# A change to a kernel

A Trainium2 kernel in raw Bass. Each change is traced through the code before it is run; then its result is given, and at the end why.

## The inputs

From the reference program:

~~~python
D_MODEL = 1024
BATCH = 1
SEQ = 512
DEPTH = 1
N_MOD = 6
EPS = 1e-6
GM_CHUNK = 128
GM_HEAD = 128
GM_GROUPS = D_MODEL // GM_HEAD
GM_WIDTH = GM_GROUPS * GM_HEAD
SSM_INNER = 2 * D_MODEL
SSM_HEAD_DIM = 64
SSM_HEADS = SSM_INNER // SSM_HEAD_DIM
SSM_GROUPS = 8
SSM_STATE = 128
SSM_CONV = 4
SSM_CHUNK = 128
CONV_DIM = SSM_INNER + 2 * SSM_GROUPS * SSM_STATE
D_FF = 4 * D_MODEL
IN_SIZES = (GM_WIDTH, GM_WIDTH, SSM_INNER, CONV_DIM, SSM_HEADS, D_MODEL, D_MODEL)
IN_WIDTH = sum(IN_SIZES)
CHUNK = 64
D_MIX = D_MODEL
D_POOL = D_MIX // 2
POOL_WINDOWS = (2, 4, 8, 16)
N_POOL_GROUPS = len(POOL_WINDOWS)
POOL_GROUP = D_POOL // N_POOL_GROUPS
D_RWKV = D_MIX - D_POOL
RWKV_HEAD = 64
N_RWKV_HEADS = D_RWKV // RWKV_HEAD
DECAY_LORA = 64
AAA_LORA = 64
D_SHIFT = 3 * D_RWKV + DECAY_LORA + AAA_LORA
D_IN = 2 * D_POOL + D_SHIFT + D_RWKV
NORM_EPS = 1e-6
GN_EPS = 64e-5
_drawn_inputs = setup_inputs
def setup_inputs(seed=0):
    out = dict(first_inputs(seed))
    for name, value in second_inputs(seed + 1).items():
        if name != "x":
            out[name + "_2"] = value
    return out
def setup_inputs(seed=0):
    import zlib
    import numpy as np
    out = dict(_drawn_inputs(seed))
    spreads = {}
    factors = {'b_mod': 2.683,
     'gm_norm_w': 8.0,
     'gm_bs': 3.859,
     'conv_b': 8.0,
     'd_skip': 5.315,
     'ssm_norm_w': 5.3,
     'pool_scale_2': 3.527,
     'a0_2': 3.133,
     'k_k_2': 6.323,
     'gn_gain_2': 3.035,
     'gn_bias_2': 7.32}
    for name, (base, spread) in spreads.items():
        noise = np.random.default_rng([zlib.crc32(name.encode()), seed]).standard_normal(out[name].shape)
        drawn = base * np.exp(spread * noise) if base else spread * noise
        out[name] = jnp.asarray(drawn.astype(out[name].dtype))
    for name, factor in factors.items():
        out[name] = (out[name] * factor).astype(out[name].dtype)
    return out
~~~

## The kernel

This version passes the check below. Parts that the changes do not touch are left out, as marked.

~~~python
from contextlib import ExitStack
import concourse.bass as bass
from concourse import mybir
F32 = mybir.dt.float32
F32R = mybir.dt.float32r
BF16 = mybir.dt.bfloat16
U8 = mybir.dt.uint8
ALU = mybir.AluOpType
ACTF = mybir.ActivationFunctionType
P = 128
EM05 = 0.6065306597126334
T = 512
NC = 4
D = 1024
KT = 8
# ... lines 16 to 18 left out
OFF = dict(u=0, v=1024, z=2048, x=4096, b=6144, c=7168, dt=8192, ga=8224, gb=9248)
OFF2 = dict(ua=0, ga=512, r=1024, k=1536, v=2048, lr=2560, gb=2688)
WINDOWS = [[("k", 0), ("r", 0), ("v", 0), ("gb", 0), ("ua", 0)],
           [("k", 1), ("r", 1), ("v", 1), ("ga", 0), ("gb", 1), ("ua", 1)],
           [("k", 2), ("r", 2), ("v", 2), ("ga", 1), ("gb", 2), ("ua", 2)],
           [("k", 3), ("r", 3), ("v", 3), ("ga", 2), ("gb", 3), ("ua", 3), ("ga", 3)]]
ORDER2 = [t for w in WINDOWS for t in w]
K7 = (0, 1, 2, 4, 5, 6, 3)
def build_program(nc, A, out, blocks):
# ... lines 28 to 32 left out
    def region(kb, *tensors):
        with ExitStack() as c:
            if kb:
                sb(f"pad_{tensors[0][0]}", [P, kb * 256], F32, c)
            return [sb(*t, c=c) for t in tensors]
    XT = sb("XT", [P, KT, T])
    ident = sb("ident", [P, P])
    ones = sb("ones", [P, P])
# ... lines 41 to 43 left out
    pcA = sb("pcA", [P, 128])
    pcB = sb("pcB", [P, 128])
    pcC = sb("pcC", [P, 64])
    modc = sb("modc", [P, 48])
    opc = sb("opc", [P, 16])
    small = sb("small", [P, 64])
    cact = sb("cact", [P, 8])
    raw = [sb(f"raw{i}", [P, KT, 128]) for i in range(3)]
    whi = [sb(f"whi{i}", [P, KT, 128], F32R) for i in range(3)]
    wlo = [sb(f"wlo{i}", [P, KT, 128], F32R) for i in range(3)]
    Hh = sb("Hh", [P, KT, T], F32R)
    Hl = sb("Hl", [P, KT, T], F32R)
    tmp = [sb(f"tmp{i}", [P, T]) for i in range(3)]
    acc = sb("acc", [P, T])
    rb = sb("rb", [P, T])
# ... lines 59 to 65 stand in the diff
        64, ("bsb", [P, KT, P]), ("dts", [P, 8, P]), ("bc", [P, 3, 32]),
        *((f"cfa{j}", [P, T]) for j in range(6)),
        *((f"xr{i}", [P, T + 3]) for i in range(2)),
        *((f"dec{i}", [P, T]) for i in range(2)),
        *((f"xdt{i}", [P, 256]) for i in range(2)),
        *((f"xd{i}", [P, 256]) for i in range(2)),
        *((f"xw{i}", [P, 256]) for i in range(2)),
        *((f"bn{i}", [P, 128]) for i in range(2)),
        ("yv", [P, NC, 256]), ("state", [P, 256]))
    CF = [stemps[0:6], cfb]
    xr, dec, xdt, xd, xw, bn = (stemps[6 + 2 * i:8 + 2 * i] for i in range(6))
    yv, state = stemps[18:20]
    wsT, wraw = region(74, ("wsT", [P, KT, P]), ("wraw", [P, KT, P]))
    GA, = region(82, ("GA", [P, KT, T]))
    GB, = region(32, ("GB", [P, KT, T]))
    R2h, R2l = region(48, ("R2h", [P, KT, T], F32R), ("R2l", [P, KT, T], F32R))
    YBh, YBl = region(0, ("YBh", [P, 16, T], F32R), ("YBl", [P, 16, T], F32R))
    mac = region(107, *((f"mac{i}", [P, P]) for i in range(2)))
    pr = region(64, *((f"pr{i}", [P, P]) for i in range(3)))
    xnat, xs = region(0, ("xnat", [P, NC, D]), ("xs", [P, NC, D]))
    wm = region(32, *((f"wm{i}", [P, KT, 256]) for i in range(4)))
    wm += region(73, *((f"wm{i}", [P, KT, 256]) for i in range(4, 8)))
    macc, = region(105, ("macc", [P, 256]))
    mrow, = region(68, ("mrow", [1, 1024]))
    names2 = [("KR0", [P, 2, T]), ("KR1", [P, 2, T]), ("bt0", [P, T]), ("bt1", [P, T]),
              ("kt0", [P, T]), ("kt1", [P, T]), ("VT", [P, T]), ("Vn", [P, T]), ("Bn", [P, T]), ("Kn", [P, T]),
              ("KA", [P, 4, 2, 2, 64]), ("QG", [P, 2, 4, 2, 64]), ("Pb", [P, 8, P]), ("Sb", [P, 8, P]),
              ("CS", [P, 9, 64]), ("Rp", [P, 8, 64])]
    names2 += [(n, [P, T]) for n in ("Ln", "Xx", "Tt", "AU", "RB", "RK", "Ww")]
    names2 += [(f"wk{i}", [P, T]) for i in range(5)]
    names2 += [("Y", [P, KT, T]), ("YT", [P, T]), ("GT", [P, T]), ("BO0", [P, T]), ("BO1", [P, T])]
    names2 += [(f"pad{i}", [P, T + 16]) for i in range(3)]
    names2 += [("LR", [P, T]), ("WU", [P, T]), ("PW", [P, T]), ("bd", [P, P]), ("fx0", [P, 32]), ("fx1", [P, 32]),
               ("rc", [P, 16]), ("omka", [P, 4]), ("mt", [P, P]), ("id64", [P, 64]), ("rs", [P, T])]
    names2 += [(f"msk{i}", [P, 64], U8) for i in range(9)]
    Z = {n[0]: t for n, t in zip(names2, region(0, *names2))}
# ... lines 102 to 106 left out
    OT, = region(0, ("OT", [P, 2, D]))
# ... lines 108 to 138 left out
    def cols(w, c0, n=128, k0=0, kt=KT):
        return w[k0 * 128:(k0 + kt) * 128, c0:c0 + n].rearrange("(k p) n -> p k n", p=P)
    W_IN, W_MOD, W2 = A["w_in"][0], A["w_mod"][0], A["w_in_2"][0]
    tiles, tile0 = [], {}
    def weight(name, *aps):
        tile0[name] = len(tiles)
        tiles.extend(aps)
    weight(("dt", 0), cols(W_IN, OFF["dt"]))
    for g in range(8):
        for j, c0 in enumerate((OFF["x"] + g * 256, OFF["x"] + g * 256 + 128, OFF["b"] + g * 128, OFF["c"] + g * 128)):
            weight(("cv", 4 * g + j), cols(W_IN, c0))
        for j in range(2):
            weight(("z", 2 * g + j), cols(W_IN, OFF["z"] + g * 256 + j * 128))
    for kind in ("v", "u", "ga", "gb"):
        for m in range(8):
            weight((kind, m), cols(W_IN, OFF[kind] + m * 128))
    for m in range(8):
        weight(("ba", m), cols(A["w_branch_gm"][0], m * 128))
    for m in range(8):
        weight(("b2", m), cols(A["w_branch_ssm"][0], m * 128, k0=8))
    for m in range(8):
        weight(("b1", m), cols(A["w_branch_ssm"][0], m * 128))
    for m in range(8):
        weight(("wo", m), cols(A["w_out"][0], m * 128))
    for f in range(2):
        for m in range(16):
            weight(("f1", 16 * f + m), cols(A["w_ff1"][0], (16 * f + m) * 128))
        for m in range(8):
            weight(("f2", 8 * f + m), cols(A["w_ff2"][0], m * 128, k0=16 * f), cols(A["w_ff2"][0], m * 128, k0=16 * f + 8))
    weight(("lr", 0), cols(W2, OFF2["lr"]))
    for n, m in ORDER2:
        weight((n + "2", m), cols(W2, OFF2[n] + m * 128))
    for m in range(8):
        weight(("o7", m), cols(A["w_out_2"][0], m * 128, kt=7))
    weight(("o8", 0), A["w_out_2"][0][7 * 128:8 * 128, :].rearrange("p (m n) -> p m n", n=P))
    NT = len(tiles)
    def last_tile(name):
        return tile0[name] + (2 if name[0] == "f2" else 1)
    N_PAR2 = 16 * 11
    N_BC, N_WS, N_W2 = N_PAR2 + 64, N_PAR2 + 80, N_PAR2 + 128
# ... lines 179 to 185 stand in the diff
    s_rx, s_xs, s_xt0 = sem("s_row_x"), sem("s_xs"), sem("s_xt0")
    s_cact, s_mrow, s_macc, s_mt = sem("s_cact"), sem("s_mrow"), sem("s_macc"), sem("s_mod_sum")
    s_modc, s_hb, s_xtt = sem("s_modc"), sem("s_hb"), sem("s_x_turned")
    s_mac, s_mtot, s_mcol = sem("s_mac"), sem("s_mtot"), sem("s_mcol")
    s_dtt, s_dtv, s_dta = sem("s_dt_turned"), sem("s_dt_dve"), sem("s_dt_act")
    s_cx, s_ca, s_c3, s_ct, s_F = sem("s_cx"), sem("s_ca"), sem("s_taps"), sem("s_tanh"), sem("s_F")
    s_seg, s_tr, s_cb, s_zt, s_yi = sem("s_seg"), sem("s_tr"), sem("s_cb"), sem("s_zt"), sem("s_yi")
    s_dec, s_bn, s_xdt, s_xw, s_M, s_st = (sem(n) for n in ("s_dec", "s_bn", "s_xdt", "s_xw", "s_M", "s_st"))
    s_yo, s_yz, s_ss, s_rs, s_yn, s_yt, s_yb = (sem(n) for n in ("s_yo", "s_yz", "s_ss", "s_rs", "s_yn", "s_yt", "s_yb"))
    s_vg, s_vt, s_v = sem("s_vg"), sem("s_v_turned"), sem("s_v")
    s_wt, s_wsT, s_vsq, s_vn = sem("s_ws_turned"), sem("s_wsT"), sem("s_vsq"), sem("s_vn")
    s_ug, s_sg, s_sgq, s_ya = sem("s_ug"), sem("s_sgu"), sem("s_sgu_q"), sem("s_ya")
    s_gate = sem("s_gate")
    s_ma, s_mb, s_mm = sem("s_mix_a"), sem("s_mix_b"), sem("s_mix")
    s_xt, s_sq, s_acc, s_sums, s_sqrt, s_rstd = (sem(n) for n in ("s_xt", "s_sq", "s_acc", "s_sums", "s_sqrt", "s_rstd"))
    s_diag, s_spread, s_nb = sem("s_diag"), sem("s_spread"), sem("s_nb")
    s_relu, s_f2 = sem("s_relu"), sem("s_relu2")
    s_hi, s_lo = sem("s_split_hi"), sem("s_split_lo")
    B_YA, B_B2, B_B1, B_MX, B_H2, B_FF, B_H3, B_Y = 8, 16, 24, 32, 40, 48, 80, 88
# ... lines 205 to 211 left out
    s_lw, s_ww, s_lx, s_xx = (sem(n) for n in ("s_lw", "s_ww", "s_lx", "s_xx"))
    s_q, s_qa, s_qd, s_p, s_pv, s_pe = (sem(n) for n in ("s_q", "s_q_act", "s_q_dve", "s_p", "s_p_act", "s_p_dve"))
    s_s, s_sc, s_sb, s_y, s_yc = (sem(n) for n in ("s_s", "s_sc", "s_sb", "s_y", "s_yc"))
    s_gm, s_gmd, s_gs, s_gn = (sem(n) for n in ("s_gm", "s_gmd", "s_gs", "s_gn"))
    s_gt, s_pu, s_pg, s_pm, s_py = (sem(n) for n in ("s_gt", "s_pool_u", "s_pool_g", "s_pool_m", "s_pool_y"))
    s_xo, s_xg = sem("s_xo"), sem("s_xg")
    s_ott, s_ot, s_out = sem("s_out_turned"), sem("s_ot"), [sem("s_out0"), sem("s_out1")]
    ring, freed_by = {}, [(s_pc, 5)] * 3
    def turn(name, sm, value, bank=None):
        b = len(ring) % 3 if bank is None else bank
        ring[name] = (BK[b], *freed_by[b])
        freed_by[b] = (sm, value)
    turn(("dt", 0), s_dta, 1)
    for q in range(32):
        g, j = divmod(q, 4)
# ... lines 227 to 250 stand in the diff
    for m in range(8):
        turn(("wo", m), s_xt, m + 1)
    turn(("sums", 0), s_sqrt, 1)
    turn(("spread", 0), s_nb, 8)
    for f in range(2):
        for m in range(16):
            turn(("f1", 16 * f + m), s_relu, 16 * f + m + 1)
        for m in range(8):
            turn(("f2", 8 * f + m), s_xt, 8 + 8 * f + m + 1)
    turn(("sums", 1), s_sqrt, 2)
    turn(("sums", 2), s_rstd, 3)
    turn(("spread", 1), s_nb, 16)
    turn(("spread", 2), s_xr, 1)
    padn, shiftn, nt2 = {("lr", 0): 1}, {("lr", 0): 1}, 0
    for f in range(4):
# ... lines 266 to 269 left out
    def turn2(name, sm, value):
        nonlocal nt2
        turn(name, sm, value, nt2 % 2)
        nt2 += 1
    turn2(("lr", 0), s_pad, 1)
    for f, window in enumerate(WINDOWS):
        turn(("dw", f), s_sgm, 2 * f + 1, 2)
        turn(("da", f), s_sgm, 2 * f + 2, 2)
        turn(("hk", f), s_ks, f + 1, 2)
        turn(("hv", f), s_bo, f + 1, 2)
        if f > 0:
            turn(("pm", f - 1), s_py, f, 2)
        for n, m in window:
            name = (n + "2", m)
            if n == "ga":
                turn2(name, s_pg, m + 1)
            elif n == "gb":
# ... lines 287 to 289 left out
    turn(("pm", 3), s_py, 4, 2)
    for m in range(8):
        turn2(("o7", m), s_xo, m + 1)
    for m in range(8):
        turn(("o8", m), s_xo, 8 + m + 1, m % 3)
    turn(("sums", 3), s_sqrt, 4, 2)
# ... lines 296 to 300 left out
        pads[("ua2", f)] = (2, (s_pu, f) if f else (s_m2, 16 + 3))
    def pad_of(name):
        return Z[f"pad{pads[name][0]}"]
    def pad_free(name):
        return pads[name][1]
    c3 = lambda ap: ap.rearrange("p (c t) -> p c t", c=NC)
    c8 = lambda ap: ap.rearrange("p (c t) -> p c t", c=8)
    two = lambda ap: ap.rearrange("p (a b t) -> p a b t", a=2, b=4)
    pair = lambda b: PS[:, b:b + 2, 0:256].rearrange("p a (b t) -> p a b t", b=4)
    h4 = lambda ap: ap.rearrange("p (h d) -> p h d", h=4)
    DT, AA, CU, NCU, EC, WE, EL, SC = (dts[:, i, :] for i in range(8))
    def sp_program(sp):
        def load(t):
            if t >= 3:
                sp.wait_ge(s_wlo, t - 2)
# ... lines 316 to 326 stand in the diff
            sp.dma_start(xnat[:, c, :], A["x"][0, c * 128:(c + 1) * 128, :]).then_inc(s_x, 16)
        for i in range(8):
            sp.dma_start(wm[i][:, :, :], cols(W_MOD, i * 256, 256)).then_inc(s_wm[i], 16)
        for t in range(3):
            load(t)
        for to, ap in fill2:
            sp.dma_start(to, ap).then_inc(s_par2, 16)
        sp.wait_ge(s_pc, 5)
        for i, name in enumerate(("dt_bias", "a_log", "d_skip")):
# ... lines 336 to 349 stand in the diff
                sp.dma_start(Z["WU"][64:128, :], A["a_up_2"][0]).then_inc(s_par2, 16)
                sp.dma_start(Z["PW"][:, :].rearrange("p (g d) -> p g d", g=4),
                             A["pool_w_2"][0].rearrange("g c d -> c g d")).then_inc(s_par2, 16)
        for c in range(NC):
            sp.wait_ge(s_ot, 2 * c + 2)
            sp.dma_start(out[0, c * 128:(c + 1) * 128, :], OT[:, c % 2, :]).then_inc(s_out[c % 2], 16)
        sp.wait_ge(s_out[0], 32)
        sp.wait_ge(s_out[1], 32)
    LEVELS = [1, 2, 4, 8, 16, 32]
    N_C0 = 16 + 3 + 4 + 2 + 4 + 9 + 2
    N_BD = N_C0 + 3
    N_MSK = N_BD + 6 * 6 + 3 * 3
    def pool_program(pool):
        pool.memset(ident[:, :], 0.0).then_inc(s_const, 1)
        pool.wait_ge(s_const, 1)
        pool.affine_select(out=ident[:, :], in_=ident[:, :], compare_op=ALU.not_equal, fill=1.0, base=0,
                           pattern=[[-1, P]], channel_multiplier=1).then_inc(s_const, 1)
        pool.memset(ones[:, :], 1.0).then_inc(s_const, 1)
        pool.wait_ge(s_const, 3)
        pool.affine_select(out=triu[:, :], in_=ones[:, :], compare_op=ALU.is_ge, fill=0.0, base=0,
                           pattern=[[1, P]], channel_multiplier=-1).then_inc(s_const, 1)
        pool.tensor_copy(identb[:, :], ident[:, :]).then_inc(s_const, 1)
        pool.memset(maskb[:, :], 0.0).then_inc(s_const, 1)
        pool.wait_ge(s_const, 6)
        pool.affine_select(out=maskb[:, :], in_=maskb[:, :], compare_op=ALU.is_ge, fill=NEG, base=0,
                           pattern=[[1, P]], channel_multiplier=-1).then_inc(s_const, 1)
# ... lines 376 to 383 stand in the diff
            for n in (4, 2):
                pool.wait_ge(s_pool, own)
                pool.tensor_tensor(w[:, 0:n, :], w[:, 0:n, :], w[:, n:2 * n, :], ALU.add).then_inc(s_pool, 1)
                own += 1
            pool.wait_ge(s_pool, own)
            if q >= 2:
                pool.wait_ge(s_mtot, q - 1)
            pool.tensor_tensor(mac[q % 2][:, :], w[:, 0, :], w[:, 1, :], ALU.add).then_inc(s_mac, 1)
        pool.wait_ge(s_tile, last_tile(("f2", 15)))
        pool.wait_ge(s_xt, 24)
        n2 = 0
        def m2(ins):
            nonlocal n2
            ins.then_inc(s_m2, 1)
            n2 += 1
        for i in range(16):
            m2(pool.memset(Z["rc"][:, i:i + 1], 1.0 / (i + 1)))
        for i in range(3):
            m2(pool.memset(Z[f"pad{i}"][:, 0:16], 0.0))
        for n in ("Ln", "AU", "RB", "RK"):
            m2(pool.memset(Z[n][:, :], 0.0))
        for n in ("Pb", "Sb"):
            m2(pool.memset(Z[n][:, :, :], 0.0))
        for i in range(2):
            pool.wait_ge(s_m2, n2)
# ... lines 409 to 424 left out
        for q, n in enumerate(LEVELS):
# ... lines 426 to 442 left out
        for m8, base, step, mult in ((M_LO, -1, -1, 1), (M_SU, -1, 1, -1), (M_U, 0, 1, -1)):
            pool.wait_ge(s_m2, n2)
            m2(pool.affine_select(out=mt[:, :], in_=ones[:, :], compare_op=ALU.is_ge, fill=0.0, base=base,
# ... lines 446 to 452 left out
    def pe_program(pe):
# ... lines 454 to 460 left out
        def gemm(name, xh, xl, base=None, at=(), order=None):
            bank, fs, fv = ring[name]
            pe.wait_ge(fs, fv)
            first, end = tile0[name], last_tile(name)
            for t in range(first, end):
                s = t % 3
                kt = tiles[t].shape[1]
                pe.wait_ge(s_whi, t + 1)
                pe.wait_ge(s_wlo, t + 1)
                for k in (order or range(kt)):
                    kk = (t - first) * KT + k
                    at_k = order.index(k) if order else kk
                    if base is not None:
                        pe.wait_ge(s_hi, base + at_k + 1)
                        pe.wait_ge(s_lo, base + at_k + 1)
                    pe.matmul(bank[:, :], whi[s][:, k, :], xh[:, kk, :], start=kk == 0, stop=False)
                    pe.matmul(bank[:, :], whi[s][:, k, :], xl[:, kk, :], start=False, stop=False)
                    last = pe.matmul(bank[:, :], wlo[s][:, k, :], xh[:, kk, :], start=False,
                                     stop=t == end - 1 and k == (order or range(kt))[-1])
                    if k == (order or range(kt))[-1]:
                        last.then_inc(s_tile, 1)
                    if k in at:
                        step()
            return bank
# ... lines 485 to 498 left out
        for i in range(1, 8, 2):
# ... lines 500 to 502 left out
            pe.wait_ge(s_wm[i], 16)
# ... lines 504 to 507 left out
            for j in range(2):
                ms = pe.matmul(bk[:, 2 * i - 2 + j:2 * i - 1 + j], macc[:, j * 128:(j + 1) * 128], ones[:, 0:1],
# ... lines 510 to 512 left out
        for i in range(1, 8, 2):
            for j in range(2):
                q = (i // 2) * 256 + j * 128
                ms = pe.matmul(bk[:, 2 * i + j:2 * i + j + 1], mrow[0:1, q:q + 128], ones[0:1, 0:1], start=True, stop=True)
# ... lines 517 to 529 left out
        def dt_steps():
# ... lines 531 to 538 left out
            pe.wait_ge(s_modc, 1)
# ... lines 540 to 542 left out
            pe.matmul(BK[7][:, 128:256], ones[:, :], AA, start=True, stop=True).then_inc(s_dtt, 1)
        def ssd(g):
# ... lines 545 to 572 left out
            for c in range(NC):
# ... lines 574 to 582 left out
                elif g > 0:
                    pe.wait_ge(s_yb, 2 * g)
# ... lines 585 to 601 left out
                yield
            yield
            yield
            yield
            for j in range(2):
                if j == 0:
                    pe.wait_ge(s_yn, g + 1)
                else:
                    pe.wait_ge(s_yb, 2 * g + 1)
                for c in range(NC):
                    tr = pe.transpose(BK[7][:, c * 128:(c + 1) * 128], yv[:, c, j * 128:(j + 1) * 128], ident[:, :])
                tr.then_inc(s_yt, 1)
                yield
            yield
        def mod_total(q):
            bank, fs, fv = ring[("mod", q)]
            pe.wait_ge(fs, fv)
            pe.wait_ge(s_mac, q + 1)
            pe.matmul(bank[:, 0:1], mac[q % 2][:, :], ones[:, 0:1], start=True, stop=True).then_inc(s_mtot, 1)
        pe.wait_ge(s_pc, 5)
        gemm(("dt", 0), Hh, Hl, 0)
        side[0] = dt_steps()
        for g in range(8):
# ... lines 625 to 637 stand in the diff
            pe.wait_ge(s_vg, m + 1)
            for c in range(NC):
                tr = pe.transpose(bank[:, c * 128:(c + 1) * 128], tmp[m % 3][:, c * 128:(c + 1) * 128], ident[:, :])
            tr.then_inc(s_vt, 1)
        for m in range(KT):
            gemm(("v", m), Hh, Hl, None, (1, 3, 5, 7))
            if m > 0:
                v_turn(m - 1)
        v_turn(7)
        drain()
        pe.wait_ge(s_par2, N_WS)
        pe.wait_ge(s_yz, 32)
        pe.wait_ge(s_yo, 32)
        for q in range(2):
            for j in range(4):
                tr = pe.transpose(BK[5 + q][:, j * 128:(j + 1) * 128], wraw[:, 4 * q + j, :], ident[:, :])
            tr.then_inc(s_wt, 1)
        def sgu(m):
            if m == 0:
                pe.wait_ge(s_vn, 1)
                pe.wait_ge(s_wsT, 2)
            if m >= 2:
                pe.wait_ge(s_sgq, m - 1)
            for c in range(NC):
# ... lines 662 to 677 stand in the diff
            gemm(("b1", m), Hh, Hl, B_B1)
        for m in range(KT):
            gemm(("wo", m), R2h, R2l, B_MX)
        def sums(n, src, sq, ac):
            bank, fs, fv = ring[("sums", n)]
            pe.wait_ge(fs, fv)
            pe.wait_ge(s_sq, sq)
            pe.wait_ge(s_acc, ac)
            for c in range(NC):
                ms = pe.matmul(bank[:, c:c + 1], src[:, c * 128:(c + 1) * 128], ones[:, 0:1], start=True, stop=True)
            ms.then_inc(s_sums, 1)
        def spread(n, src):
            bank, fs, fv = ring[("spread", n)]
            pe.wait_ge(fs, fv)
            pe.wait_ge(s_diag, n + 1)
            pe.matmul(bank[:, :], ones[:, :], src[:, :], start=True, stop=True).then_inc(s_spread, 1)
        sums(0, acc, 8, 7)
        spread(0, rb)
        for f in range(2):
            for m in range(16):
                gemm(("f1", 16 * f + m), Hh, Hl, B_H2)
            for m in range(KT):
                gemm(("f2", 8 * f + m), YBh, YBl, B_FF + 16 * f)
# ... lines 701 to 890 left out
        gemm(("lr", 0), Hh, Hl, B_H3)
        for f in range(4):
            main[0] = prep(f)
            for n, m in WINDOWS[f]:
                gemm((n + "2", m), Hh, Hl, None, ALL)
# ... lines 896 to 899 left out
        for m in range(KT):
            gemm(("o7", m), Hh, Hl, B_Y, ALL, K7)
        drain()
        t = tile0[("o8", 0)]
# ... lines 904 to 908 left out
        for m in range(KT):
            bank, fs, fv = ring[("o8", m)]
            pe.wait_ge(fs, fv)
            pe.matmul(bank[:, :], whi[s][:, m, :], Hh[:, 7, :], start=True, stop=False)
            pe.matmul(bank[:, :], whi[s][:, m, :], Hl[:, 7, :], start=False, stop=False)
            pe.matmul(bank[:, :], wlo[s][:, m, :], Hh[:, 7, :], start=False, stop=True).then_inc(s_tile, 1)
# ... lines 915 to 929 left out
    def act_program(act):
# ... lines 931 to 947 left out
        def slot(name):
            for t in range(tile0[name], last_tile(name)):
                hi(t + 2)
# ... lines 951 to 969 left out
        for m in range(KT):
            b = tmp[m % 3]
            act.wait_ge(s_xtt, 8 + m + 1)
            act.wait_ge(s_modc, 2)
            if m >= 3:
                act.wait_ge(s_lo, m - 2)
            act.activation(b[:, :], BK[5 + m % 2][:, :], ACTF.Identity, scale=opc[:, m:m + 1],
                           bias=modc[:, m:m + 1]).then_inc(s_hb, 1)
            act.wait_ge(s_hb, m + 1)
            act.activation(Hh[:, m, :], b[:, :], ACTF.Copy).then_inc(s_hi, 1)
# ... lines 980 to 998 left out
        def conv(q):
            g, j = divmod(q, 4)
            tile = (2 * g, 2 * g + 1, 16 + g, 24 + g)[j]
            bank = bank_of(("cv", q))
# ... lines 1003 to 1022 left out
        def ssd(g):
# ... lines 1024 to 1053 left out
            for j in range(2):
                act.wait_ge(s_yt, 2 * g + j + 1)
                act.activation(YB[:, 2 * g + j, :], BK[7][:, :], ACTF.Copy,
                               scale=col("ssm_norm_w", 2 * g + j)).then_inc(s_yb, 1)
                yield
            yield
        slot(("dt", 0))
        side[0] = dt_steps()
        for g in range(8):
            for j in range(4):
                slot(("cv", 4 * g + j))
                step(3)
                conv(4 * g + j)
            for j in range(2):
                slot(("z", 2 * g + j))
# ... lines 1069 to 1075 left out
        for m in range(KT):
            slot(("v", m))
# ... lines 1078 to 1098 left out
        for m in range(KT):
            slot(("u", m))
# ... lines 1101 to 1105 left out
            act.activation(tmp[m % 2][:, :], bank[:, :], ACTF.Gelu_apprx_tanh).then_inc(s_ug, 1)
        for kind, G in (("ga", GA), ("gb", GB)):
            for m in range(KT):
                slot((kind, m))
                bank = bank_of((kind, m))
                if kind == "gb" and m == 0:
                    act.wait_ge(s_sg, 8)
                act.activation(G[:, m, :], bank[:, :], ACTF.Sigmoid).then_inc(s_gate, 1)
        act.wait_ge(s_tile, last_tile(("gb", 7)))
        for m in range(KT):
            act.wait_ge(s_ya, m + 1)
            act.activation(Hh[:, m, :], YA[:, m, :], ACTF.Copy).then_inc(s_hi, 1)
        act.wait_ge(s_lo, B_YA + 8)
# ... lines 1119 to 1121 left out
        for m in range(KT):
            slot(("ba", m))
        act.wait_ge(s_tile, last_tile(("ba", 7)))
        for m in range(KT):
            act.activation(Hh[:, m, :], YB[:, m, :], ACTF.Copy).then_inc(s_hi, 1)
        for m in range(KT):
            slot(("b2", m))
        for m in range(KT):
            slot(("b1", m))
# ... lines 1131 to 1142 left out
        for m in range(KT):
            slot(("wo", m))
# ... lines 1145 to 1150 left out
        for m in range(KT):
# ... lines 1152 to 1154 left out
            act.activation(Hh[:, m, :], tmp[m % 3][:, :], ACTF.Identity, bias=modc[:, 24 + m:25 + m]).then_inc(s_hi, 1)
        for f in range(2):
            for m in range(16):
                i = 16 * f + m
                slot(("f1", i))
# ... lines 1160 to 1170 left out
            for m in range(KT):
                slot(("f2", 8 * f + m))
                if f == 1:
                    act.wait_ge(s_xt, 16 + m + 1)
                    for i, to in enumerate((acc, rb)):
# ... lines 1176 to 1189 left out
        for m in range(KT):
# ... lines 1191 to 1193 left out
            act.activation(Hh[:, m, :], tmp[m % 3][:, :], ACTF.Copy).then_inc(s_hi, 1)
# ... lines 1195 to 1332 left out
        def tile_steps(name, n):
            for k in range(n):
                step()
                if k == 2:
                    slot(name)
        slot(("lr", 0))
# ... lines 1339 to 1346 left out
        def y_hi(m):
            act.wait_ge(s_py, m + 1) if m < 4 else act.wait_ge(s_gn, m - 3)
            act.activation(Hh[:, m, :], Y[:, m, :], ACTF.Copy).then_inc(s_hi, 1)
# ... lines 1350 to 1381 left out
    def dve_program(v):
        side, main = [iter(())], [iter(())]
        nown = 0
        def own(ins):
            nonlocal nown
            ins.then_inc(s_dve, 1)
            nown += 1
# ... lines 1389 to 1405 left out
        def slot(name):
            for t in range(tile0[name], last_tile(name)):
                lo(t + 2)
# ... lines 1409 to 1425 left out
        for i in range(0, 8, 2):
            v.wait_ge(s_wm[i], 16)
# ... lines 1428 to 1430 left out
            for k in range(1, KT):
                v.wait_ge(s_dve, nown)
                e = v.scalar_tensor_tensor(out=macc[:, :], in0=wm[i][:, k, :], scalar=cact[:, k:k + 1], in1=macc[:, :],
                                           op0=ALU.mult, op1=ALU.add)
# ... lines 1435 to 1440 left out
        v.tensor_tensor(modc[:, 0:16], BK[7][:, 0:16], colr("b_mod", 0, 16), ALU.add).then_inc(s_modc, 1)
        v.wait_ge(s_modc, 1)
        v.tensor_scalar(opc[:, 0:8], modc[:, 8:16], 1.0, None, ALU.add).then_inc(s_modc, 1)
        lo(0)
        lo(1)
        for m in range(KT):
            v.wait_ge(s_hi, m + 1)
            split_lo(Hl[:, m, :], tmp[m % 3][:, :], Hh[:, m, :]).then_inc(s_lo, 1)
# ... lines 1449 to 1455 left out
        def dt_steps():
            v.wait_ge(s_dtt, 1)
            v.wait_ge(s_par2, N_BC)
            v.tensor_tensor(c4(SC), c4(ring[("dtT",)][0][:, 0:128]), bcast(0), ALU.add).then_inc(s_dtv, 1)
            yield
            v.wait_ge(s_dta, 4)
            v.tensor_scalar(CU, DT, 1.0, None, ALU.add).then_inc(s_dtv, 1)
# ... lines 1463 to 1468 left out
            own(v.tensor_tensor(AA, AA, NCU, ALU.add))
            own(v.tensor_tensor(CU, CU, NCU, ALU.add))
# ... lines 1471 to 1477 left out
            v.scalar_tensor_tensor(out=DT, in0=SC, scalar=0.0, in1=AA, op0=ALU.max, op1=ALU.add).then_inc(s_dtv, 1)
# ... lines 1479 to 1486 left out
            v.tensor_tensor(WE, BK[7][:, 128:256], NCU, ALU.add).then_inc(s_dtv, 1)
        for b in xr:
            v.memset(b[:, 0:3], 0.0)
        def conv(q):
# ... lines 1491 to 1495 left out
            for tap in range(3):
                if tap > 0:
                    v.wait_ge(s_dve, nown)
                e = v.scalar_tensor_tensor(out=a[:, :], in0=b[:, tap:tap + T], scalar=cw(tap, tile), in1=a[:, :],
                                           op0=ALU.mult, op1=ALU.add)
# ... lines 1501 to 1505 left out
            v.scalar_tensor_tensor(out=F[:, :], in0=F[:, :], scalar=1.0, in1=a[:, :], op0=ALU.add,
                                   op1=ALU.mult).then_inc(s_F, 1)
        def gate_z(i):
# ... lines 1509 to 1511 left out
            v.scalar_tensor_tensor(out=F[:, :], in0=F[:, :], scalar=1.0, in1=ring[("z", i)][0][:, :], op0=ALU.add,
                                   op1=ALU.mult).then_inc(s_F, 1)
        def mod_total(q):
            v.wait_ge(s_mtot, q + 1)
            v.tensor_tensor(modc[:, 16 + q:17 + q], ring[("mod", q)][0][:, 0:1], colr("b_mod", 16 + q, 1),
                            ALU.add).then_inc(s_mcol, 1)
        def ssd(g):
# ... lines 1519 to 1541 left out
            for c in range(NC):
# ... lines 1543 to 1551 left out
                elif c < NC - 1:
# ... lines 1553 to 1556 left out
                    v.tensor_tensor(state[:, :], state[:, :], bz[:, 256:512], ALU.add).then_inc(s_st, 1)
                v.wait_ge(s_yi, n + 1)
                v.wait_ge(s_xdt, n + 1)
                if c == 0:
                    v.wait_ge(s_yt, 2 * g)
                    v.tensor_tensor(yc, by[:, 0:256], b[:, :], ALU.add).then_inc(s_yo, 1)
                    v.wait_ge(s_yo, n + 1)
                else:
                    own(v.tensor_tensor(yc, by[:, 0:256], b[:, :], ALU.add))
# ... lines 1566 to 1568 left out
                    own(v.tensor_tensor(yc, yc, b[:, :], ALU.add))
# ... lines 1570 to 1574 left out
                v.tensor_tensor_reduce(b[:, :], yc, yc, 1.0, 0.0, ALU.mult, ALU.add,
# ... lines 1576 to 1580 left out
            for c in range(NC):
                e = v.tensor_scalar(yv[:, c, :], yv[:, c, :], small[:, 12 + c:13 + c], None, ALU.mult)
            e.then_inc(s_yn, 1)
            yield
            yield
            yield
            for j in range(2):
                yield
            yield
        slot(("dt", 0))
        side[0] = dt_steps()
        for g in range(8):
            for j in range(4):
                q = 4 * g + j
# ... lines 1595 to 1611 stand in the diff
        drain()
        for q in range(2):
            v.wait_ge(s_wt, q + 1)
            v.wait_ge(s_yt, 16)
            v.tensor_tensor(wsT[:, 4 * q:4 * q + 4, :], h4(BK[5 + q][:, :]),
                            triu[:, :].unsqueeze(1).to_broadcast([P, 4, P]), ALU.mult).then_inc(s_wsT, 1)
        v.wait_ge(s_vsq, 5)
        own(v.reciprocal(small[:, 16:20], small[:, 16:20]))
        v.wait_ge(s_dve, nown)
        for c in range(NC):
            e = v.tensor_scalar(V[:, c, :], V[:, c, :], small[:, 16 + c:17 + c], None, ALU.mult)
        e.then_inc(s_vn, 1)
        def sgu(m):
            q = tmp[2]
            v.wait_ge(s_sg, m + 1)
            if m > 0:
                v.wait_ge(s_ya, m)
            v.scalar_tensor_tensor(out=c3(q[:, :]), in0=c3(BK[3 + m % 2][:, :]), scalar=col("gm_norm_w", m),
                                   in1=bsb[:, m, :].unsqueeze(1).to_broadcast([P, NC, P]), op0=ALU.mult,
                                   op1=ALU.add).then_inc(s_sgq, 1)
# ... lines 1632 to 1645 stand in the diff
        for m in range(KT):
            v.wait_ge(s_hi, B_B2 + m + 1)
            split_lo(R2l[:, m, :], YB[:, 8 + m, :], R2h[:, m, :]).then_inc(s_lo, 1)
        for m in range(KT):
            slot(("ba", m))
# ... lines 1651 to 1656 stand in the diff
        for i, kind in enumerate(("b2", "b1")):
            for m in range(KT):
                slot((kind, m))
                bank = bank_of((kind, m))
                q = tmp[m % 3]
                v.wait_ge(s_gate, 16)
                v.tensor_tensor(q[:, :], GB[:, m, :], bank[:, :], ALU.mult).then_inc(s_mb, 1)
                v.wait_ge(s_mb, 8 * i + m + 1)
                v.wait_ge(s_ma, 8)
                e = v.tensor_tensor(GA[:, m, :], GA[:, m, :], q[:, :], ALU.add)
                if i == 0:
                    own(e)
                else:
                    e.then_inc(s_mm, 1)
                    v.wait_ge(s_hi, B_MX + m + 1)
                    split_lo(R2l[:, m, :], GA[:, m, :], R2h[:, m, :]).then_inc(s_lo, 1)
        def add_square(to, b, sq, ac):
# ... lines 1674 to 1676 left out
            v.tensor_tensor(to[:, :], to[:, :], b[:, :], ALU.add).then_inc(s_acc, 1)
        for m in range(KT):
            slot(("wo", m))
            bank = bank_of(("wo", m))
            v.wait_ge(s_xt0, m + 1)
            v.wait_ge(s_mcol, 32)
            v.scalar_tensor_tensor(out=XT[:, m, :], in0=bank[:, :], scalar=modc[:, 16 + m:17 + m], in1=XT[:, m, :],
                                   op0=ALU.mult, op1=ALU.add).then_inc(s_xt, 1)
# ... lines 1685 to 1689 left out
        def norm_splits(n, scale, bias):
            bank = ring[("spread", n)][0]
            v.wait_ge(s_spread, n + 1)
            for m in range(KT + 1):
# ... lines 1694 to 1699 left out
                if m > 0:
                    j = m - 1
                    v.wait_ge(s_hi, (B_H2, B_H3)[n] + j + 1)
                    if bias is None:
                        split_lo(Hl[:, j, :], tmp[j % 3][:, :], Hh[:, j, :]).then_inc(s_lo, 1)
                    else:
                        v.scalar_tensor_tensor(out=Hl[:, j, :], in0=tmp[j % 3][:, :], scalar=bias(j),
                                               in1=Hh[:, j, :].bitcast(F32), op0=ALU.add,
# ... lines 1708 to 1713 left out
        norm_splits(0, lambda m: opc[:, 8 + m:9 + m], lambda m: modc[:, 24 + m:25 + m])
        for f in range(2):
            for m in range(16):
                i = 16 * f + m
                slot(("f1", i))
# ... lines 1719 to 1723 left out
            for m in range(KT):
                slot(("f2", 8 * f + m))
                bank = bank_of(("f2", 8 * f + m))
                v.scalar_tensor_tensor(out=XT[:, m, :], in0=bank[:, :], scalar=modc[:, 40 + m:41 + m], in1=XT[:, m, :],
                                       op0=ALU.mult, op1=ALU.add).then_inc(s_xt, 1)
                if f == 1 and m > 0:
                    for i, to in enumerate((acc, rb)):
# ... lines 1731 to 1747 left out
        own(v.tensor_tensor(opc[:, 0:8], colr("final_norm_w", 0, 8), colr("norm_gain_2", 0, 8), ALU.mult))
        v.wait_ge(s_dve, nown)
        v.wait_ge(s_xt, 24)
        norm_splits(1, lambda m: opc[:, m:m + 1], None)
# ... lines 1752 to 1755 left out
        own(v.tensor_scalar(Z["omka"][:, :], colr("k_a_2", 0, 4), -1.0, 1.0, ALU.mult, ALU.add))
        v.wait_ge(s_m2, N_C0)
        def shift(name, tile, dst):
# ... lines 1759 to 1764 left out
            v.scalar_tensor_tensor(out=dst[:, :], in0=d[:, :], scalar=col("shift_mu_2", tile), in1=b[:, 16:],
                                   op0=ALU.mult, op1=ALU.add).then_inc(s_shift, 1)
        def prep(f):
# ... lines 1768 to 1771 left out
            for s in range(8 * len(WINDOWS[f])):
                if f == 0 and s == 0:
                    shift(("lr", 0), 12, Z["LR"])
                if s == late + 2:
# ... lines 1776 to 1778 left out
                    own(v.tensor_tensor_scan(WCS[:, :], Z["rs"][:, :], WSG[:, :], 0.0, ALU.mult, ALU.add))
# ... lines 1780 to 1818 left out
                if s == 23:
                    v.wait_ge(s_dve, nown)
                    own(v.tensor_scalar(q[:, :], WA[:, :], col("k_a_2", f), Z["omka"][:, f:f + 1], ALU.mult, ALU.add))
# ... lines 1822 to 1862 left out
        def rwkv(f):
# ... lines 1864 to 1902 left out
            for c in range(1, 7):
                v.wait_ge(s_s, 6 * f + c)
                v.wait_ge(s_pe, 2 * f + 1)
                v.scalar_tensor_tensor(out=CS[:, c + 1, :], in0=BK[7][:, 0:64], scalar=fx[:, 24 + c:25 + c],
                                       in1=CS[:, c + 1, :], op0=ALU.mult, op1=ALU.add).then_inc(s_sc, 1)
                if c == 2:
                    v.wait_ge(s_p, 3 * f + 3)
                    v.tensor_tensor(Z["Rp"][:, :, :].rearrange("p (j a) t -> p a j t", a=2), pair(3),
                                    KR[:, 1, :].rearrange("p (j a t) -> p a j t", j=4, a=2), ALU.add).then_inc(s_pe, 1)
# ... lines 1912 to 1915 left out
            v.scalar_tensor_tensor(out=YT[:, :], in0=BK[7][:, :], scalar=-1.0 / 64, in1=YT[:, :], op0=ALU.mult,
                                   op1=ALU.add).then_inc(s_gmd, 1)
# ... lines 1918 to 1927 left out
            own(v.scalar_tensor_tensor(out=YT[:, :], in0=YT[:, :], scalar=col("gn_bias_2", f), in1=Z[f"BO{f % 2}"][:, :],
                                       op0=ALU.add, op1=ALU.add))
# ... lines 1930 to 1935 left out
        def pool_sum(m, i):
# ... lines 1937 to 1944 left out
            own(v.tensor_tensor(others[i % 2][:, 16:], src[:, 16:], src[:, 16 - n:T + 16 - n], ALU.add))
# ... lines 1946 to 1962 left out
        def tile_steps(name, n):
            for k in range(n):
                step()
                if k == 4:
                    slot(name)
        slot(("lr", 0))
# ... lines 1969 to 1976 left out
        def y_lo(m, at):
            v.wait_ge(s_hi, B_Y + at + 1)
            split_lo(Hl[:, m, :], Y[:, m, :], Hh[:, m, :]).then_inc(s_lo, 1)
        for at, m in enumerate(K7):
            y_lo(m, at)
        for m in range(KT):
# ... lines 1983 to 1985 left out
            v.tensor_tensor(XT[:, m, :], XT[:, m, :], bank[:, :], ALU.add).then_inc(s_xo, 1)
        drain()
        y_lo(7, 7)
        for m in range(KT):
            v.wait_ge(s_tile, NT + m)
            v.wait_ge(s_xo, m + 1)
            v.tensor_tensor(XT[:, m, :], XT[:, m, :], ring[("o8", m)][0][:, :], ALU.add).then_inc(s_xo, 1)
# ... lines 1993 to 2009 left out
def kernel(**inputs):
# ... lines 2011 to 2016 left out
    for name in _INS:
        a = _np.ascontiguousarray(inputs[name])
        arrays[f"in_{name}_dram"] = a
        args[name] = nc.dram_tensor(f"in_{name}_dram", a.shape, _mybir.dt.from_np(a.dtype), kind="ExternalInput").ap()
    outs = []
    for i, (shape, dtype) in enumerate(_OUTS):
        dt = _mybir.dt.from_np(_np.dtype(dtype))
        outs.append(nc.dram_tensor(f"out_{i}_dram", shape, dt, kind="ExternalOutput").ap())
# ... lines 2025 to 2027 left out
~~~

## The check

Each version is built for the chip and then run in the instruction-level simulator with its race detector on. The run must end, and the outputs must be finite and agree with the reference within bounds. A version can fail by a data race, a semaphore race, a deadlock, NaN or inf, wrong values, a read of memory that it has not written, or a refusal by the build. The simulator fills memory that was never written with NaN and refuses most reads of bytes that still belong to an earlier tile.

## Change 1, to the kernel above

~~~diff
--- before.py
+++ after.py
@@ -59,7 +59,7 @@
     EPS, GEPS, warm = small[:, 0:1], small[:, 1:2], small[:, 60:61]
     YB, = region(0, ("YB", [P, 16, T]))
     V, = region(32, ("V", [P, NC, D]))
-    mbuf = region(32, *((f"mbuf{i}", [P, KT, P]) for i in range(4)))
+    mbuf = region(68, ("mbuf0", [P, KT, P])) + region(98, *((f"mbuf{i}", [P, KT, P]) for i in (1, 2)))
     cfb = region(48, *((f"cfb{j}", [P, T]) for j in range(6)))
     YA, = region(48, ("YA", [P, KT, T]))
     (bsb, dts, bc, *stemps) = region(
@@ -179,7 +179,7 @@
     s_const, s_par, s_x, s_par2 = sem("s_const"), sem("s_par"), sem("s_x"), sem("s_par2")
     s_wm = [sem(f"s_wm{i}") for i in range(8)]
     s_raw = [sem(f"s_raw{i}") for i in range(3)]
-    s_mraw = s_wm[4:8]
+    s_mraw = s_wm[4:7]
     s_whi, s_wlo, s_tile = sem("s_whi"), sem("s_wlo"), sem("s_tile")
     s_dve, s_act, s_pool = sem("s_dve_own"), sem("s_act_own"), sem("s_pool_own")
     s_pt, s_pc = sem("s_par_turned"), sem("s_par_cols")
@@ -227,24 +227,26 @@
         turn(("cv", q), s_ca, q + 1)
         if q == 0:
             turn(("dtT",), s_dtv, 1)
-        if q > 0:
-            turn(("mod", q - 1), s_mcol, q)
         if j == 3:
             for jj in range(2):
                 turn(("z", 2 * g + jj), s_F, 6 * g + 5 + jj)
-    turn(("mod", 31), s_mcol, 32)
     for m in range(8):
         turn(("v", m), s_vg, m + 1)
         if m > 0:
             turn(("vt", m - 1), s_v, m)
     turn(("vt", 7), s_v, 8)
-    for m in range(8):
-        turn(("u", m), s_ug, m + 1)
-    for i, kind in enumerate(("ga", "gb")):
-        for m in range(8):
-            turn((kind, m), s_gate, 8 * i + m + 1)
-    for m in range(8):
-        turn(("ba", m), s_ma, m + 1)
+    MODS = [(kind, m) for kind in ("u", "ga", "gb", "ba") for m in range(8)]
+    for q, (kind, m) in enumerate(MODS):
+        if kind == "u":
+            turn((kind, m), s_ug, m + 1)
+        elif kind == "ba":
+            turn((kind, m), s_ma, m + 1)
+        else:
+            turn((kind, m), s_gate, 8 * (kind == "gb") + m + 1)
+        if q > 1:
+            turn(("mod", q - 2), s_mcol, q - 1)
+    turn(("mod", 30), s_mcol, 31)
+    turn(("mod", 31), s_mcol, 32)
     for i, kind in enumerate(("b2", "b1")):
         for m in range(8):
             turn((kind, m), s_mb, 8 * i + m + 1)
@@ -316,11 +318,11 @@
             kt = tiles[t].shape[1]
             sp.dma_start(raw[t % 3][:, 0:kt, :], tiles[t]).then_inc(s_raw[t % 3], 16)
         def load_mod(q):
-            if q < 4:
-                sp.wait_ge(s_modc, 1)
+            if q < 3:
+                sp.wait_ge(s_yb, 16)
             else:
-                sp.wait_ge(s_mac, q - 3)
-            sp.dma_start(mbuf[q % 4][:, :, :], cols(W_MOD, (16 + q) * 128)).then_inc(s_mraw[q % 4], 16)
+                sp.wait_ge(s_mac, q - 2)
+            sp.dma_start(mbuf[q % 3][:, :, :], cols(W_MOD, (16 + q) * 128)).then_inc(s_mraw[q % 3], 16)
         for to, ap in fill1:
             sp.dma_start(to, ap).then_inc(s_par, 16)
         for c in range(NC):
@@ -336,14 +338,14 @@
             sp.dma_start(bc[:, i, :], A[name].to_broadcast([P, 32])).then_inc(s_par2, 16)
         sp.dma_start(bsb[:, :, :], A["gm_bs"].rearrange("a g i -> a (g i)").to_broadcast([P, D])
                      .rearrange("p (g i) -> p g i", g=KT)).then_inc(s_par2, 16)
-        mod_after = {tile0[("cv", q)] + 2: q for q in range(32)}
+        mod_after = {tile0[name] + 2: q for q, name in enumerate(MODS)}
         for t in range(3, NT):
             load(t)
-            if t in mod_after:
-                load_mod(mod_after[t])
             if t == tile0[("u", 0)] + 2:
                 sp.wait_ge(s_yb, 16)
                 sp.dma_start(wraw[:, :, :], A["gm_ws"][0].rearrange("g i j -> i g j")).then_inc(s_par2, 16)
+            if t in mod_after:
+                load_mod(mod_after[t])
             if t == tile0[("lr", 0)] + 2:
                 sp.wait_ge(s_xt, 24)
                 sp.dma_start(Z["WU"][0:64, :], A["w_up_2"][0]).then_inc(s_par2, 16)
@@ -376,8 +378,8 @@
         own = 0
         pool.wait_ge(s_cact, 1)
         for q in range(32):
-            w = mbuf[q % 4]
-            pool.wait_ge(s_mraw[q % 4], 16 * (q // 4 + 2))
+            w = mbuf[q % 3]
+            pool.wait_ge(s_mraw[q % 3], 16 * (q // 3 + 2))
             pool.tensor_tensor(w[:, :, :], w[:, :, :], cact[:, :].unsqueeze(2).to_broadcast([P, KT, P]),
                                ALU.mult).then_inc(s_pool, 1)
             own += 1
@@ -625,13 +627,10 @@
             for j in range(4):
                 q = 4 * g + j
                 gemm(("cv", q), Hh, Hl, None, (1, 4, 7))
-                if q > 0:
-                    mod_total(q - 1)
             for j in range(2):
                 gemm(("z", 2 * g + j), Hh, Hl, None, (1, 4, 7))
             drain()
             side[0] = ssd(g)
-        mod_total(31)
         def v_turn(m):
             bank, fs, fv = ring[("vt", m)]
             pe.wait_ge(fs, fv)
@@ -662,16 +661,14 @@
                 ms = pe.matmul(BK[3 + m % 2][:, c * 128:(c + 1) * 128], V[:, c, m * 128:(m + 1) * 128], wsT[:, m, :],
                                start=True, stop=True)
             ms.then_inc(s_sg, 1)
-        for m in range(KT):
-            gemm(("u", m), Hh, Hl)
-            if m > 0:
-                sgu(m - 1)
-        sgu(7)
-        for kind in ("ga", "gb"):
-            for m in range(KT):
-                gemm((kind, m), Hh, Hl)
-        for m in range(KT):
-            gemm(("ba", m), Hh, Hl, B_YA)
+        for q, (kind, m) in enumerate(MODS):
+            gemm((kind, m), Hh, Hl, B_YA if kind == "ba" else None)
+            if kind == "u" and m > 0 or (kind, m) == ("ga", 0):
+                sgu(q - 1)
+            if q > 1:
+                mod_total(q - 2)
+        mod_total(30)
+        mod_total(31)
         for m in range(KT):
             gemm(("b2", m), R2h, R2l, B_B2)
         for m in range(KT):
@@ -1595,17 +1592,12 @@
                 slot(("cv", q))
                 step(3)
                 conv(q)
-                if q > 0:
-                    mod_total(q - 1)
             for j in range(2):
                 slot(("z", 2 * g + j))
                 step(3)
                 gate_z(2 * g + j)
             drain()
             side[0] = ssd(g)
-        mod_total(31)
-        v.wait_ge(s_mcol, 32)
-        own(v.tensor_scalar(opc[:, 8:16], modc[:, 32:40], 1.0, None, ALU.add))
         for m in range(KT):
             slot(("v", m))
             step(4)
@@ -1632,14 +1624,12 @@
             v.wait_ge(s_ug, m + 1)
             v.wait_ge(s_sgq, m + 1)
             v.tensor_tensor(YA[:, m, :], q[:, :], tmp[m % 2][:, :], ALU.mult).then_inc(s_ya, 1)
-        for m in range(KT):
-            slot(("u", m))
-            if m > 0:
-                sgu(m - 1)
-        sgu(7)
-        for kind in ("ga", "gb"):
-            for m in range(KT):
-                slot((kind, m))
+        for q, (kind, m) in enumerate(MODS[0:24]):
+            slot((kind, m))
+            if kind == "u" and m > 0 or (kind, m) == ("ga", 0):
+                sgu(q - 1)
+            if q > 1:
+                mod_total(q - 2)
         for m in range(KT):
             v.wait_ge(s_hi, B_YA + m + 1)
             split_lo(Hl[:, m, :], YA[:, m, :], Hh[:, m, :]).then_inc(s_lo, 1)
@@ -1651,6 +1641,11 @@
             bank = bank_of(("ba", m))
             v.wait_ge(s_gate, m + 1)
             v.tensor_tensor(GA[:, m, :], GA[:, m, :], bank[:, :], ALU.mult).then_inc(s_ma, 1)
+            mod_total(22 + m)
+        mod_total(30)
+        mod_total(31)
+        v.wait_ge(s_mcol, 32)
+        own(v.tensor_scalar(opc[:, 8:16], modc[:, 32:40], 1.0, None, ALU.add))
         for m in range(KT):
             v.wait_ge(s_hi, B_B1 + m + 1)
             split_lo(Hl[:, m, :], YB[:, m, :], Hh[:, m, :]).then_inc(s_lo, 1)
~~~

### Trace

1. Hunks in the diff's order.
 - Regions: four `mbuf` at 32 KiB become `mbuf0` at 68 and `mbuf1`, `mbuf2` at 98.
 - `s_mraw`: four semaphores become three, `s_wm[4:7]`.
 - Ring: the `mod` turns move from the `cv` tiles to `u`/`ga`/`gb`/`ba` (`MODS`, 32 names), each two places behind.
 - `load_mod`: the first three loads wait `s_yb` 16, later ones `s_mac` q-2; index q%3.
 - SP loop: `mod_after` is keyed on `MODS`; the `wraw` load now precedes `load_mod`.
 - Pool: index q%3, threshold `16 * (q // 3 + 2)`.
 - PE: `mod_total` leaves the `cv` loop; one `MODS` loop holds gemm, sgu and mod_total.
 - DVE: the same, with `mod_total(22 + m)` in the `ba` loop and `opc[:, 8:16]` computed after it.

2. Semaphore counts. The `wm` load gives each of `s_wm[4..6]` 16. q=0 expects 16*(0+2)=32, q=3 expects 48, q=31 (slot 1) expects 16*12=192; slot 1 carries q=1,4,...,31, which is 11 loads, and 16+176=192. Each load waits for the pool to finish the previous user of its slot: q=3 waits `s_mac` 1, q=31 waits 29, which is mod 28 in slot 1. Counts close.

3. Ring order. The turns run u0, u1, u2, mod0, u3, mod1, ..., ba7, mod29, mod30, mod31. PE issues gemm q, then `mod_total(q - 2)`, then 30 and 31. The same order. Can it deadlock? Counting from u0, mod0 is entry 3 and u4 entry 6, the same bank, so u4 waits `s_mcol` 1. DVE gives that in trip q=2 after `slot(u2)` and `sgu(1)`; PE's `sgu(1)` and `mod_total(0)` are both issued in trip q=2, before u4. In the `ba` phase DVE does `s_ma` m+1 and then `mod_total(22 + m)`, matching PE at q=24+m. SP at load q needs mod q-3 reduced, and the pool's mac reuse then needs PE's `mod_total(q - 5)`, issued in trip q-3, whose weights are already requested. No cycle is visible.

4. First trip of the new buffers: are the old tenants of 68..72 and 98..106 dead? `region(64, ...)` puts `bsb` (8*128*4 = 4 KiB) at 64..68 and `dts` (4 KiB) at 68..72. After `bc` (384 bytes), `cfa` (12 KiB), `xr` (4120 bytes), `dec` (4 KiB), `xdt` and `xd` (2 KiB each), `xw` spans about 96.4..98.4, `bn` reaches 99.4, `yv` 103.4 and `state` 104.4. The wait `s_yb` 16 follows the last `s_yt`, so PE's last transpose of `yv` is done, and the last `s_yn` sits behind it. DVE's scan temporaries of g=7 are spent by then. `bsb`, read by `sgu`, is outside 68..72. `GA` ends at 82+16=98, exactly where `mbuf1` starts; `mac` starts at 107, above 106. First trip closes.

5. What later tenants use 68..72 while mods still run? `R2h, R2l` is `region(48, ...)`, each 8*512*4 = 16 KiB: `R2h` 48..64, `R2l` 64..80. Slice `R2l[:, m, :]` occupies 64+2m..66+2m, so m=2 is 68..70 and m=3 is 70..72. These two slices are the whole of `mbuf0`. In the earlier kernel all mods had ended before the v phase, so the question did not arise. Slot 0 now serves q=0,3,...,21,24,27,30.

6. When is `R2l` written? DVE, after the `MODS[0:24]` loop and the YA splits, runs `v.wait_ge(s_hi, B_B2 + m + 1)` and `split_lo(R2l[:, m, :], ...)`, before any `slot(("ba", m))`. Its last mod before that is q=23's `mod_total(21)`, which waits `s_mtot` 22. So mod 21's use of slot 0 is ordered before the write. That one closes.

7. q=24. SP issues it after `load(tile0[("ba", 0)] + 2)`, whose wait is `s_wlo >= tile0[("ba", 0)]`. DVE's `slot` does `lo(t + 2)`, so that count is met from the slot of gb5. The other wait is `s_mac` 22. Hence the DMA into `mbuf0` may begin around gb5 to gb7, and the pool's multiply in place follows it. What orders these with DVE's write of `R2l[:, 2, :]`? DVE waits only for `s_hi`, from ACT; ACT's printed waits there are `s_tile` of gb7, `s_ya` and `s_lo`. None carries `s_mac` 25 or `s_mraw[0]` at q=24's value 160. In the other direction, SP's waits for q=24 do not include the split. DVE's first wait that implies mod 24 is `mod_total(24)`, at `ba` m=2, after the writes. Lines 1119 to 1121 of ACT are left out, but the diff leaves them untouched, and a wait there for mod 24's result would itself be a new obstacle. The pair is unordered: the DMA write, and the pool's reads and writes, of 68..72 against DVE's write of the same bytes. The Trainium skill's architecture page states that engines synchronize only through semaphores and that unsynchronized access to the same memory is a hazard.

8. q=27 and q=30. q=27's load needs `s_wlo >= tile0[("ba", 3)]`, which DVE reaches in `slot(("ba", 0))`, after the `R2l` splits. This DMA therefore overwrites finished slices 2 and 3. PE reads them in `gemm(("b2", m), R2h, R2l, B_B2)`, after `mod_total(31)`, so it multiplies by weight products in place of the low parts. Even a run without a reported race would be refused at b2's read of `R2l`, whose bytes then belong to `mbuf0`; on a chip the b2 values would be wrong, finite ones.

9. Remaining places. `mbuf1` and `mbuf2` at 98..106 meet none of the printed regions live in these phases, such as `YB` 0..32, `V` and later `GB` 32..48, `YA` 48..64 and `wsT`/`wraw` 74..82. `opc[:, 8:16]` is computed before the printed `norm_splits(0, ...)`, and `modc` columns 16 on are read after `s_mcol` 32 in the `wo` loop. Operands are unchanged in kind: the pool works only in SBUF. These close.

10. Weighing. The fault is `mbuf0` shared with `R2l`. It shows first as q=24's transfer and pool pass against DVE's split writes, which no semaphore orders. The overwrites by q=27 and q=30 are certain but come later, and show only at b2's read of `R2l`. The forecast is a data race, with a refused read of `R2l` the fallback.

Verdict before the run: it fails with a data race (chance of passing: 3 in 100).

### Result

The version failed with a data race.

~~~text
RaceCondition: Single-core race (core 0)
WRITE(R2l) without proper synchronization with prior op READ(mbuf0) which is Pool instruction #112, but this WRITE is only synchronized with Pool instructions through #100.
Prior Instruction I-820 :  PL TensorTensor wait:S[s_mtot]>=23 out=[dt.float32@mac0_set:[[128, 128], [1, 128]]] in=[dt.float32@mbuf0_set:[[1024, 128], [1, 128]], dt.float32@mbuf0_set+128:[[1024, 128], [1, 128]]] op=AluOpType.add  update:S[s_mac]++1
Current Instruction I-15758 : DVE TensorTensor wait:S[s_split_hi]>=19 out=[dt.float32r@R2l_set+1024:[[4096, 128], [1, 512]]] in=[dt.float32@YB_set+5120:[[8192, 128], [1, 512]], dt.float32@R2h_set+1024:[[4096, 128], [1, 512]]] op=AluOpType.subtract  update:S[s_split_lo]++1
~~~

## Trying a fix

Step 7 found this fault: the message's WRITE(R2l), at `+1024` (m=2), is ordered only through Pool #100, while Pool #112 reads `mbuf0` with `s_mtot` >= 23, which is q=24. One repair is to take `mbuf0` off `R2l`; rotating two buffers at 98..106 supplies that.

~~~diff
--- before.py
+++ after.py
@@ -60,5 +60,5 @@
     YB, = region(0, ("YB", [P, 16, T]))
     V, = region(32, ("V", [P, NC, D]))
-    mbuf = region(68, ("mbuf0", [P, KT, P])) + region(98, *((f"mbuf{i}", [P, KT, P]) for i in (1, 2)))
+    mbuf = region(98, *((f"mbuf{i}", [P, KT, P]) for i in range(2)))
     cfb = region(48, *((f"cfb{j}", [P, T]) for j in range(6)))
     YA, = region(48, ("YA", [P, KT, T]))
@@ -180,5 +180,5 @@
     s_wm = [sem(f"s_wm{i}") for i in range(8)]
     s_raw = [sem(f"s_raw{i}") for i in range(3)]
-    s_mraw = s_wm[4:7]
+    s_mraw = s_wm[4:6]
     s_whi, s_wlo, s_tile = sem("s_whi"), sem("s_wlo"), sem("s_tile")
     s_dve, s_act, s_pool = sem("s_dve_own"), sem("s_act_own"), sem("s_pool_own")
@@ -319,9 +319,9 @@
             sp.dma_start(raw[t % 3][:, 0:kt, :], tiles[t]).then_inc(s_raw[t % 3], 16)
         def load_mod(q):
-            if q < 3:
+            if q < 2:
                 sp.wait_ge(s_yb, 16)
             else:
-                sp.wait_ge(s_mac, q - 2)
-            sp.dma_start(mbuf[q % 3][:, :, :], cols(W_MOD, (16 + q) * 128)).then_inc(s_mraw[q % 3], 16)
+                sp.wait_ge(s_mac, q - 1)
+            sp.dma_start(mbuf[q % 2][:, :, :], cols(W_MOD, (16 + q) * 128)).then_inc(s_mraw[q % 2], 16)
         for to, ap in fill1:
             sp.dma_start(to, ap).then_inc(s_par, 16)
@@ -379,6 +379,6 @@
         pool.wait_ge(s_cact, 1)
         for q in range(32):
-            w = mbuf[q % 3]
-            pool.wait_ge(s_mraw[q % 3], 16 * (q // 3 + 2))
+            w = mbuf[q % 2]
+            pool.wait_ge(s_mraw[q % 2], 16 * (q // 2 + 2))
             pool.tensor_tensor(w[:, :, :], w[:, :, :], cact[:, :].unsqueeze(2).to_broadcast([P, KT, P]),
                                ALU.mult).then_inc(s_pool, 1)
~~~

Both buffers lie at 98..106, clear of `R2l` at 64..80, `GA` and `mac`. Load q waits for `s_mac` q-1, so mod q-2 has left its buffer; q=31 expects 16*17=272, and 16 loads after the first 16 give it. The tighter wait needs PE's `mod_total(q - 4)`, issued in trip q-2, whose weights are already loaded, so no cycle appears. The risk is an ordering hidden in a left-out line, against old scan temporaries. Chance of passing: 88 in 100.

The patched version passed the check.

The run reports no unordered access with two buffers at 98..106 (the patched version was not run on a chip). Taking `mbuf0` off `R2l` was not the only possible repair: writing slices 2 and 3 of `R2l` only after the pool's last use of `mbuf0`, that of q=30, would also separate the two uses. The patch cures the fault: no `mod` load touches `R2l` any more. It gives up the third buffer, so load q now waits for the sum of q-2 instead of q-3, while the move to `MODS` stays. The printed lines show no other place to mend.

## Why change 1 failed

The deciding rule is in the message: a write must be synchronized with prior reads of the same bytes. Before the change two things protected these lines: `mbuf` lay at 32..48, away from `R2l`, and `mod_total(31)` preceded the v phase.

A chip would be harmed: the Trainium skill's architecture page says engines synchronize only through semaphores, and by the code q=27 and q=30 overwrite finished `R2l` slices before `b2` reads them (not run).

The trace in hindsight. Steps 5 to 7 decided it, and they hold: the 68..72 overlap, the `mod_total(21)` bound and q=24 as the unordered use of `mbuf0`. The message names that use's Pool read, not its DMA. Step 4 leaned on left-out lines for the temporaries of g=7; the patched version keeps its first two loads at 98..106 behind `s_yb` 16 and passes, which bears that part out, though it no longer uses 68..72. Step 7's open doubt, the left-out ACT lines, is settled: they carry no order that helps. Step 8's second fault (q=27 and q=30 overwriting `R2l`) was not run; the patched version does not have it, since its buffers miss 64..80. Step 3 found no cycle with three buffers; the patched version's tighter wait closes none either.

To carry over. When a change moves a streamed load into a later phase, lay its buffers in bytes against every region written or still to be read in that phase, including ones written ahead of their use. Where bytes are shared, find the waits that keep each use of the buffer, up to the last, out of the span from the other region's write to its last read.
